# A change to a kernel

A Trainium2 kernel in Tile. Each change is traced through the code before it is run; then its result is given, and at the end why.

## The inputs

From the reference program:

~~~python
D_MODEL = 1024
BATCH = 1
SEQ = 2048
DEPTH = 1
CHUNK = 64
Q_BLOCK = 128
MEM_LEN = 256
FOX_HEAD_DIM = 64
FOX_WIDTH = 3 * D_MODEL // 8
FOX_HEADS = FOX_WIDTH // FOX_HEAD_DIM
MLSTM_HEADS = 4
MLSTM_WIDTH = 3 * D_MODEL // 8
MLSTM_HEAD_DIM = MLSTM_WIDTH // MLSTM_HEADS
MEM_HEADS = 4
MEM_WIDTH = D_MODEL // 4
MEM_HEAD_DIM = MEM_WIDTH // MEM_HEADS
MIX_WIDTH = FOX_WIDTH + MLSTM_WIDTH + MEM_WIDTH
CONV_WIDTH = 4
LN_EPS = 1e-5
DEEPNORM_ALPHA = (2.0 * DEPTH) ** 0.25
DEEPNORM_BETA = (8.0 * DEPTH) ** -0.25
IN_SPLITS = (FOX_WIDTH, FOX_WIDTH, FOX_WIDTH, FOX_HEADS, FOX_WIDTH,
             MLSTM_WIDTH, MLSTM_WIDTH, MLSTM_WIDTH, MLSTM_HEADS, MLSTM_HEADS, MLSTM_WIDTH, MLSTM_WIDTH,
             MEM_WIDTH, MEM_WIDTH)
IN_COLS = sum(IN_SPLITS)
kernel_name = "fox_mlstm_memory_hybrid_deepnorm"
_first_inputs = setup_inputs
~~~

The reference program's inputs, by name, type and shape:

~~~text
x: float32 [1, 2048, 1024]
mem: float32 [1, 256, 1024]
w_in: float32 [1, 1024, 3982]
fox_f_bias: float32 [1, 6]
mlstm_conv_w: float32 [1, 4, 768]
mlstm_conv_b: float32 [1, 768]
mlstm_i_bias: float32 [1, 4]
mlstm_f_bias: float32 [1, 4]
mlstm_norm_g: float32 [1, 384]
w_mem_kv: float32 [1, 1024, 512]
w_out: float32 [1, 1024, 1024]
ln_g: float32 [1, 1024]
ln_b: float32 [1, 1024]
~~~

## The kernel

This version passes the check below.

~~~python
import math
from contextlib import ExitStack
import numpy as np
import concourse.bass as bass
import concourse.tile as tile
from concourse import mybir
from concourse.masks import make_identity
from concourse._compat import with_exitstack
F32 = mybir.dt.float32
F32R = mybir.dt.float32r
BF16 = mybir.dt.bfloat16
AF = mybir.ActivationFunctionType
ALU = mybir.AluOpType
AX = mybir.AxisListType
PSUM = bass.MemoryType.PSUM
DRAM = bass.MemoryType.DRAM
P = 128
D = 1024
T = 2048
KT = D // P
BLK = 512
NBLK = T // BLK
FH, FD = 6, 64
LH, LD = 4, 96
LW = LH * LD
MH = 4
NMEM = 256
EPS = 1e-5
ALPHA = 2.0 ** 0.25
NEG = -1e30
KAPPA_INV = 4.0 * math.sqrt(LD)
O_FQ, O_FK, O_FV, O_FF, O_FZ = 0, 384, 768, 1152, 1158
O_MQ, O_MK, O_MV, O_MI, O_MF, O_MO, O_MZ = 1542, 1926, 2310, 2694, 2698, 2702, 3086
O_RQ, O_RZ = 3470, 3726
def _cols():
    r = lambda a, n: list(range(a, a + n))
    groups = [r(O_FF, 6) + r(O_MF, 4) + r(O_MI, 4) + r(O_RZ, 256)]
    groups += [r(O_RQ, 128), r(O_RQ + 128, 128)]
    groups += [r(O_MQ + 128 * j, 128) for j in range(3)]
    groups += [r(O_MK + 128 * j, 128) for j in range(3)]
    rows = r(O_MV, LW) + r(O_MO, LW) + r(O_MZ, LW)
    groups += [rows[288 * j:288 * (j + 1)] for j in range(4)]
    for p in range(FH // 2):
        for h in (2 * p, 2 * p + 1):
            groups.append(r(O_FQ + 64 * h, 64) + r(O_FK + 64 * h, 64))
        groups.append(r(O_FV + 128 * p, 128) + r(O_FZ + 128 * p, 128))
    return groups
GROUPS = _cols()
G_GATE, G_RQ, G_LQK, G_LROW, G_FOX = 0, 1, 3, 9, 13
MGROUPS = [list(range(0, 128)), list(range(128, 256)), list(range(256, 512))]
def _offsets(groups):
    off, o = [], 0
    for g in groups:
        off.append(o)
        o += KT * len(g)
    return off, o
W_OFF, W_TOT = _offsets(GROUPS)
M_OFF, M_TOT = _offsets(MGROUPS)
@with_exitstack
def kernel_body(ctx: ExitStack, tc: tile.TileContext, xt, x, wg, memt, wm, wo, cw, gb, ng, lg, lb, out):
    nc = tc.nc
    PE, ACT, DVE, POOL, SP = nc.tensor, nc.scalar, nc.vector, nc.gpsimd, nc.sync
    def pool(name, bufs, space=None):
        kw = {"space": space} if space is not None else {}
        return ctx.enter_context(tc.tile_pool(name=name, bufs=bufs, **kw))
    cp = pool("const", 1)
    sp = pool("sb", 2)
    pp = pool("ps", 1, PSUM)
    dp = pool("dram", 1, DRAM)
    BUFS = dict(x=16, raw=3, w=5, kb=5, qb=3, v=8, p=2, ph=2, pl=3, acc=2, ot=1, zs=4, tz=2, y=2,
                ta=6, cst=2, st=2, mx=2, pj=2, o=1, ms=1, sm=3, gs=6)
    n = [0]
    def sb(shape, dt, tag, name=None):
        n[0] += 1
        return sp.tile(shape, dt, tag=tag, name=f"{name or tag}_{n[0]}", bufs=BUFS[tag])
    def ps(tag):
        n[0] += 1
        return pp.tile([P, 512], F32, tag=tag, name=f"{tag}_{n[0]}", bufs=BUFS[tag])
    def const(shape, dt, name):
        return cp.tile(shape, dt, tag=name, name=name)
    def dram(shape, dt, name):
        return dp.tile(shape, dt, tag=name, name=name)
    mm = PE.matmul
    def dma(out, in_):
        fix = lambda a: a.bitcast(F32) if a.dtype == F32R else a
        SP.dma_start(out=fix(out), in_=fix(in_))
    ident = const([P, P], F32, "ident")
    make_identity(nc, ident)
    ident_r = const([P, P], F32R, "ident_r")
    DVE.tensor_copy(ident_r, ident)
    ident_b = const([P, P], BF16, "ident_b")
    DVE.tensor_copy(ident_b, ident)
    stack2 = const([P, 64], F32, "stack2")
    DVE.tensor_tensor(stack2, ident[:, 0:64], ident[:, 64:128], op=ALU.add)
    twos = const([P, 1], F32, "twos")
    POOL.memset(twos, 2.0)
    mrow_b = const([P, P], BF16, "mrow_b")
    POOL.memset(mrow_b, 0.0)
    POOL.affine_select(mrow_b, mrow_b, pattern=[[-1, P]], compare_op=ALU.is_ge, fill=NEG, base=0,
                       channel_multiplier=1)
    mcol_b = const([P, 2, P], BF16, "mcol_b")
    POOL.memset(mcol_b[:, 0, :], NEG)
    POOL.memset(mcol_b[:, 1, :], 0.0)
    POOL.affine_select(mcol_b[:, 1, :], mcol_b[:, 1, :], pattern=[[1, P]], compare_op=ALU.is_ge, fill=NEG,
                       base=0, channel_multiplier=-1)
    ones_c = const([FH, 1], F32, "ones_c")
    POOL.memset(ones_c, 1.0)
    mhalf = const([P, LH], F32, "mhalf")
    POOL.memset(mhalf, -0.5)
    gb_sb = const([P, 14], F32, "gb_sb")
    dma(out=gb_sb, in_=gb.partition_broadcast(P))
    ng_sb = const([P, LW], F32, "ng_sb")
    cw_sb = const([P, 6, 5], F32, "cw_sb")
    zero_r = const([2, NMEM], F32R, "zero_r")
    POOL.memset(zero_r.bitcast(F32), 0.0)
    tail = const([P, 6, 3], F32, "tail")
    POOL.memset(tail, 0.0)
    cc = const([FH, 1], F32, "ccarry")
    POOL.memset(cc, 0.0)
    mcar = const([LH, 1], F32, "mcarry")
    POOL.memset(mcar, 0.0)
    NKM, NQM = 5, 3
    KMB = [const([P, BLK], F32R, f"km{i}") for i in range(NKM)]
    QMB = [const([P, BLK], F32R, f"qm{i}") for i in range(NQM)]
    for t_ in KMB + QMB:
        POOL.memset(t_.bitcast(F32)[64:68, :], 1.0)
    rot = {"k": 0, "q": 0}
    def km_next():
        rot["k"] += 1
        return KMB[(rot["k"] - 1) % NKM]
    def qm_next():
        rot["q"] += 1
        return QMB[(rot["q"] - 1) % NQM]
    qk_scr = [dram([2 * LW, BLK], F32, f"qk_scr{b}") for b in range(NBLK)]
    row_scr = [dram([P, LH * 97 + 2 * LW], F32, f"row_scr{t}") for t in range(T // P)]
    c_scr = [dram([FH, 2, BLK], F32, f"c_scr{b}") for b in range(NBLK)]
    m_scr = [dram([LH, BLK], F32, f"m_scr{b}") for b in range(NBLK)]
    d_scr = [dram([LH, 4], F32, f"d_scr{b}") for b in range(NBLK)]
    y_scr = [dram([BLK, D], F32, f"y_scr{b}") for b in range(NBLK)]
    km_scr = {}
    kb_scr = {}
    v_scr = {}
    def split(raw, dst_hi, dst_lo):
        ACT.copy(dst_hi, raw)
        DVE.tensor_tensor(dst_lo, raw, dst_hi.bitcast(F32), op=ALU.subtract)
    def load_w(src, off, ncol):
        hi, lo = [], []
        nk = 8 if ncol == 128 else 4
        for k0 in range(0, KT, nk):
            raw = sb([P, 1152], F32, "raw")
            dma(out=raw[:, 0:nk * ncol], in_=src[:, off + k0 * ncol:off + (k0 + nk) * ncol])
            h = sb([P, 1152], F32R, "w", "wh")
            l = sb([P, 1152], F32R, "w", "wl")
            split(raw[:, 0:nk * ncol], h[:, 0:nk * ncol], l[:, 0:nk * ncol])
            hi.append(h)
            lo.append(l)
        def acc(part, k):
            t_ = (hi if part == 0 else lo)[k // nk]
            return t_[:, (k % nk) * ncol:(k % nk + 1) * ncol]
        return acc
    xs = {}
    def load_x(b):
        hi, lo = [], []
        for k0 in range(0, KT, 2):
            raw = sb([P, 1152], F32, "raw")
            dma(out=raw[:, 0:1024], in_=xt[b, :, k0 * BLK:(k0 + 2) * BLK])
            h = sb([P, 1024], F32R, "x", "xh")
            l = sb([P, 1024], F32R, "x", "xl")
            split(raw[:, 0:1024], h, l)
            hi.append(h)
            lo.append(l)
        xs[b] = lambda part, k: (hi if part == 0 else lo)[k // 2][:, (k % 2) * BLK:(k % 2 + 1) * BLK]
    PASSES = ((0, 0), (0, 1), (1, 0))
    def proj_cols(w, xa, nfree=BLK):
        t_ = ps("pj")
        for k in range(KT):
            for i, (a, b) in enumerate(PASSES):
                mm(t_[:, 0:nfree], w(a, k), xa(b, k), start=(k == 0 and i == 0), stop=(k == KT - 1 and i == 2))
        return t_
    def proj_rows(w, xa, c0, dst):
        for k in range(KT):
            for i, (a, b) in enumerate(PASSES):
                mm(dst, xa(a, k)[:, c0:c0 + P], w(b, k), start=(k == 0 and i == 0), stop=(k == KT - 1 and i == 2))
    def make_q(src):
        qm, qb = qm_next(), sb([P, BLK], F32R, "qb")
        ACT.activation(qm[0:64, :], src, AF.Copy, scale=0.125)
        DVE.scalar_tensor_tensor(qb[64:128, :], src, 0.125, qm[0:64, :].bitcast(F32), op0=ALU.mult,
                                 op1=ALU.subtract)
        dma(out=qb[0:64, :], in_=qm[0:64, :])
        return qm, qb
    def make_k(src, nk, lo_part):
        km, kb = km_next(), sb([P, BLK], F32R, "kb")
        ACT.copy(kb[64:128, 0:nk], src)
        if lo_part:
            ACT.copy(km[0:64, 0:nk], src)
            DVE.tensor_tensor(kb[0:64, 0:nk], src, km[0:64, 0:nk].bitcast(F32), op=ALU.subtract)
        else:
            DVE.tensor_tensor(kb[0:64, 0:nk], src, kb[64:128, 0:nk].bitcast(F32), op=ALU.subtract)
            dma(out=km[0:64, 0:nk], in_=kb[64:128, 0:nk])
        return km, kb
    def att_max(it):
        qm, ks, diag = it["qm"], it["ks"], it["diag"]
        npc = len(ks)
        m4 = sb([P, 4], F32, "sm", "m4")
        if not diag:
            km = ks[0][0]
            for s2 in range(2):
                t_ = ps("mx")
                for s in range(2):
                    mm(t_[:, s * 256:(s + 1) * 256], qm[0:64, (2 * s2 + s) * P:(2 * s2 + s + 1) * P],
                       km[0:64, 0:NMEM], start=True, stop=True)
                DVE.tensor_reduce(m4[:, 2 * s2:2 * s2 + 2], t_.rearrange("p (s k) -> p s k", s=2), axis=AX.X,
                                  op=ALU.max)
        else:
            mp = sb([P, 4, NBLK], F32, "sm", "mp")
            for s in range(4):
                for i, (km, kb, nk) in enumerate(ks):
                    dg = i == npc - 1
                    t_ = ps("mx")
                    ncol = (s + 1) * P if dg else BLK
                    w_ = max(256, ncol)
                    mm(t_[:, 0:w_], qm[0:66, s * P:(s + 1) * P], km[0:66, 0:w_], start=True, stop=not dg)
                    if dg:
                        mm(t_[:, s * P:(s + 1) * P], ident_b, mrow_b, start=False, stop=True)
                    DVE.reduce_max(mp[:, s, i:i + 1], t_[:, 0:ncol], axis=AX.X)
            if npc > 1:
                DVE.reduce_max(m4, mp[:, :, 0:npc], axis=AX.X)
            else:
                m4 = mp[:, :, 0]
        r8 = sb([P, 2, 4], F32R, "sm", "r8")
        DVE.tensor_scalar(r8[:, 0, :], m4, -1.0, None, op0=ALU.mult)
        DVE.scalar_tensor_tensor(r8[:, 1, :], m4, -1.0, r8[:, 0, :].bitcast(F32), op0=ALU.mult, op1=ALU.subtract)
        t_ = ps("ms")
        PE.transpose(t_.bitcast(F32R)[0:8, 0:P], r8.rearrange("p a b -> p (a b)"), ident_r)
        rr = sb([8, P], F32R, "sm", "rr")
        DVE.tensor_copy(rr, t_[0:8, 0:P])
        for i in range(2):
            dma(out=qm[66 + i:67 + i, :], in_=rr[4 * i:4 * i + 4, :])
    def att_sum(it):
        qm, qb, ks, diag, vget = it["qm"], it["qb"], it["ks"], it["diag"], it["v"]
        o = ps("o")
        chunks = []
        for i in reversed(range(len(ks))):
            km, kb, nk = ks[i]
            dg = diag and i == len(ks) - 1
            for j in range(nk // P):
                chunks.append((km, kb, j, i, min(j * P, 256) if dg else 0, dg))
        hold = diag and len(ks) == 1
        acc = None
        for ci, (km, kb, j, i, q0, dg) in enumerate(chunks):
            nq = BLK - q0
            last = ci == len(chunks) - 1
            st = ps("st")
            kc = slice(j * P, (j + 1) * P)
            mm(st[:, 0:nq], km[0:68, kc], qm[0:68, q0:BLK], start=True, stop=False)
            if dg and j < 3:
                mm(st[:, 0:P], ident_b, mcol_b[:, 1, :], start=False, stop=False)
            elif dg:
                mm(st[:, 0:256], ident_b, mcol_b.rearrange("p a b -> p (a b)"), start=False, stop=False)
            mm(st[:, 0:nq], kb[:, kc], qb[:, q0:BLK], start=False, stop=True)
            p_ = sb([P, BLK], F32, "acc" if ci == 0 else "p")
            ph = sb([P, BLK], F32R, "ph")
            pl = sb([P, BLK], F32R, "pl")
            ACT.activation(p_[:, 0:nq], st[:, 0:nq], AF.Exp)
            ACT.copy(ph[:, 0:nq], p_[:, 0:nq])
            DVE.tensor_tensor(pl[:, 0:nq], p_[:, 0:nq], ph[:, 0:nq].bitcast(F32), op=ALU.subtract)
            v_ = vget(i, j)
            mm(o[:, q0:BLK], v_, ph[:, 0:nq], start=(ci == 0), stop=False)
            if hold and ci == 0:
                held = (v_, pl)
            else:
                mm(o[:, q0:BLK], v_, pl[:, 0:nq], start=False, stop=last and not hold)
            if ci == 0:
                acc = p_
            else:
                POOL.tensor_tensor(acc[:, q0:BLK], acc[:, q0:BLK], p_[:, 0:nq], op=ALU.add)
        if hold:
            mm(o, held[0], held[1], start=False, stop=True)
        ot = sb([P, BLK], F32, "ot")
        ACT.copy(ot, o)
        t_ = ps("ms")
        for s in range(4):
            mm(t_[:, s * 64:(s + 1) * 64], ot[:, s * P:(s + 1) * P], stack2, start=True, stop=True)
        for s in range(4):
            mm(t_[:, 256 + s:257 + s], acc[:, s * P:(s + 1) * P], twos, start=True, stop=True)
        rec = sb([P, 4], F32, "sm", "rec")
        DVE.reciprocal(rec, t_[:, 256:260])
        yt = it["y"]
        DVE.tensor_tensor(yt, t_[:, 0:256].rearrange("p (s d) -> p s d", s=4),
                          rec.unsqueeze(2).broadcast_to([P, 4, 64]), op=ALU.mult)
        DVE.tensor_tensor(yt, yt, it["zs"], op=ALU.mult)
    def put_y(b, col, ytile, w_):
        dma(out=y_scr[b][:, col:col + w_].rearrange("(s p) c -> p s c", p=P), in_=ytile)
    def gates(hf, g14):
        f10 = g14[:, :, 0:10]
        def small(name):
            return sb([P, 8, 10], F32, "gs", name)
        nx, ax, e, z2, h_ = (small(s) for s in ("nx", "ax", "e", "z2", "hh"))
        z = ax
        DVE.tensor_scalar(nx, f10, 0.0, None, op0=ALU.min)
        DVE.scalar_tensor_tensor(ax, f10, -1.0, f10, op0=ALU.mult, op1=ALU.max)
        ACT.activation(e, ax, AF.Exp, scale=-1.0)
        DVE.tensor_scalar(z, e, 2.0, None, op0=ALU.add)
        DVE.reciprocal(z2, z)
        DVE.tensor_tensor(z, e, z2, op=ALU.mult)
        DVE.tensor_tensor(z2, z, z, op=ALU.mult)
        DVE.tensor_scalar(h_, z2, 1.0 / 17.0, None, op0=ALU.mult)
        for d_ in (15, 13, 11, 9, 7, 5, 3):
            DVE.scalar_tensor_tensor(h_, h_, 1.0 / d_, z2, op0=ALU.add, op1=ALU.mult)
        DVE.scalar_tensor_tensor(h_, h_, 1.0, z, op0=ALU.add, op1=ALU.mult)
        res = []
        lsps = []
        for bi in range(2):
            lsp = sb([P, 4, 68], F32, "tz", "lsp")
            bs = slice(4 * bi, 4 * bi + 4)
            POOL.memset(lsp, 0.0)
            DVE.scalar_tensor_tensor(lsp[:, :, 0:6], h_[:, bs, 0:6], -2.0, nx[:, bs, 0:6], op0=ALU.mult, op1=ALU.add)
            DVE.scalar_tensor_tensor(lsp[:, :, 32:36], h_[:, bs, 6:10], -2.0, nx[:, bs, 6:10], op0=ALU.mult,
                                     op1=ALU.add)
            DVE.tensor_copy(lsp[:, :, 64:68], g14[:, bs, 10:14])
            lsps.append(lsp)
        for bi in range(2):
            b = 2 * hf + bi
            lsp = lsps[bi]
            t_ = ps("ms")
            for s in range(4):
                PE.transpose(t_[0:68, s * P:(s + 1) * P], lsp[:, s, :], ident)
            crow = sb([FH, BLK], F32, "ta", "crow")
            DVE.tensor_tensor_scan(crow, ones_c.broadcast_to([FH, BLK]), t_[0:6, :], cc, op0=ALU.mult, op1=ALU.add)
            DVE.tensor_copy(cc, crow[:, BLK - 1:BLK])
            nch = sb([FH, BLK], F32R, "ta", "nch")
            ncl = sb([FH, BLK], F32R, "ta", "ncl")
            DVE.tensor_scalar(nch, crow, -1.0, None, op0=ALU.mult)
            DVE.scalar_tensor_tensor(ncl, crow, -1.0, nch.bitcast(F32), op0=ALU.mult, op1=ALU.subtract)
            dma(out=c_scr[b][:, 0, :], in_=nch)
            dma(out=c_scr[b][:, 1, :], in_=ncl)
            v3 = lambda a: a.rearrange("p (c t) -> p c t", t=P)
            ends = lambda a: v3(a)[:, :, P - 1:P]
            bc = lambda a: a.broadcast_to([LH, 4, P])
            qrow = sb([P, BLK], F32, "ta", "qrow")
            POOL.memset(qrow, 0.0)
            lf = sb([LH, BLK], F32, "ta", "lf")
            ACT.copy(lf, t_[32:36, :])
            br = sb([LH, BLK], F32, "ta", "br")
            for s in range(4):
                cs = slice(s * P, (s + 1) * P)
                DVE.tensor_tensor_scan(br[:, cs], ones_c[0:LH].broadcast_to([LH, P]), lf[:, cs], 0.0, op0=ALU.mult,
                                       op1=ALU.add)
            ii = lf
            ACT.copy(ii, t_[64:68, :])
            ar = qrow[0:4, :]
            DVE.tensor_tensor(ar, ii, br, op=ALU.subtract)
            ml = lf
            for s in range(4):
                cs = slice(s * P, (s + 1) * P)
                DVE.tensor_tensor_scan(ml[:, cs], ar[:, cs], ar[:, cs], -3e38, op0=ALU.max, op1=ALU.max)
            mc = sb([LH, 5, 1], F32, "sm", "mc")
            DVE.tensor_copy(mc[:, 0, :], mcar)
            DVE.tensor_tensor_scan(mc[:, 1:5, 0], ends(ml)[:, :, 0], ends(br)[:, :, 0], mc[:, 0, :], op0=ALU.max,
                                   op1=ALU.add)
            DVE.tensor_copy(mcar, mc[:, 4, :])
            mt = ml
            DVE.tensor_tensor(v3(mt), v3(ml), bc(mc[:, 0:4, :]), op=ALU.max)
            DVE.tensor_tensor(v3(qrow[32:36, :]), bc(mc[:, 0:4, :]), v3(mt), op=ALU.subtract)
            DVE.scalar_tensor_tensor(qrow[64:68, :], br, -1.0, mt, op0=ALU.mult, op1=ALU.subtract)
            DVE.tensor_tensor(v3(qrow[96:100, :]), v3(ar), bc(ends(mt)), op=ALU.subtract)
            nm = br
            DVE.tensor_scalar(nm, mt, -1.0, None, op0=ALU.mult)
            dma(out=m_scr[b][:, :], in_=nm)
            de = sb([LH, 4], F32, "sm", "de")
            DVE.tensor_tensor(de, mc[:, 0:4, 0], ends(mt)[:, :, 0], op=ALU.subtract)
            ACT.activation(de, de, AF.Exp)
            dma(out=d_scr[b][:, :], in_=de)
            t2 = ps("ms")
            for s in range(4):
                PE.transpose(t2[:, s * P:(s + 1) * P], qrow[:, s * P:(s + 1) * P], ident)
            t2v = t2.rearrange("p (s q c) -> p s q c", s=4, q=4)
            acol = cp.tile([P, 4, 4], F32, tag=f"acol{b % 2}", name=f"acol{b}")
            exq = cp.tile([P, 4, 3, 4], F32, tag=f"exq{b % 2}", name=f"exq{b}")
            DVE.tensor_copy(acol, t2v[:, :, 0, 0:4])
            ACT.activation(exq, t2v[:, :, 1:4, 0:4], AF.Exp)
            dec = cp.tile([P, LH, 4], F32, tag=f"dec{b % 2}", name=f"dec{b}")
            dma(out=dec.rearrange("p h c -> p (h c)"),
                         in_=d_scr[b].rearrange("h c -> (h c)").unsqueeze(0).broadcast_to([P, LH * 4]))
            res.append((acol, exq, dec))
        return res
    cstate = [None]
    c0 = sb([LD, LH, 97], F32, "cst")
    POOL.memset(c0, 0.0)
    cstate[0] = c0
    def ml_cols(j, b, w):
        t_ = proj_cols(w, xs[b])
        u = sb([P, 516], F32, "ta", "u")
        DVE.tensor_copy(u[:, 0:3], tail[:, j, :])
        ACT.copy(u[:, 3:515], t_)
        DVE.tensor_copy(tail[:, j, :], u[:, 512:515])
        v_ = sb([P, 516], F32, "ta", "cv")
        ACT.activation(v_[:, 0:512], t_, AF.Identity, scale=cw_sb[:, j, 3:4], bias=cw_sb[:, j, 4:5])
        for i in range(3):
            DVE.scalar_tensor_tensor(v_[:, 0:512], u[:, i:i + 512], cw_sb[:, j, i:i + 1], v_[:, 0:512], op0=ALU.mult,
                                     op1=ALU.add)
        ACT.activation(u[:, 0:512], v_[:, 0:512], AF.Tanh, scale=0.5)
        DVE.scalar_tensor_tensor(v_[:, 0:512], u[:, 0:512], 1.0, v_[:, 0:512], op0=ALU.add, op1=ALU.mult)
        dma(out=qk_scr[b][j * P:(j + 1) * P, :], in_=v_[:, 0:512])
    def ml_rows(g, tt, w):
        b, s = tt // 4, tt % 4
        t_ = ps("pj")
        proj_rows(w, xs[b], s * P, t_[:, 0:288])
        lo_, hi_ = 288 * g, 288 * (g + 1)
        stg = sb([P, 292], F32, "tz", "stg")
        a, e = max(lo_, 0), min(hi_, LW)
        if a < e:
            nh = (e - a) // LD
            h0 = a // LD
            vv = stg[:, 0:nh * 97].rearrange("p (h e) -> p h e", e=97)
            POOL.memset(vv[:, :, 96:97], 1.0)
            ACT.copy(vv[:, :, 0:96], t_[:, 0:nh * LD].rearrange("p (h e) -> p h e", e=LD))
            dma(out=row_scr[tt][:, h0 * 97:(h0 + nh) * 97], in_=stg[:, 0:nh * 97])
        a, e = max(lo_, LW), min(hi_, 2 * LW)
        if a < e:
            c = slice(a - lo_, e - lo_)
            o_ = sb([P, 292], F32, "tz", "stg")
            ACT.activation(o_[:, 0:e - a], t_[:, c], AF.Tanh, scale=0.5)
            DVE.tensor_scalar(o_[:, 0:e - a], o_[:, 0:e - a], 0.5, 0.5, op0=ALU.mult, op1=ALU.add)
            dma(out=row_scr[tt][:, 388 + a - LW:388 + e - LW], in_=o_[:, 0:e - a])
        a, e = max(lo_, 2 * LW), min(hi_, 3 * LW)
        if a < e:
            c = slice(a - lo_, e - lo_)
            o_ = sb([P, 292], F32, "tz", "stg")
            ACT.activation(o_[:, 0:e - a], t_[:, c], AF.Tanh, scale=0.5)
            DVE.scalar_tensor_tensor(o_[:, 0:e - a], o_[:, 0:e - a], 1.0, t_[:, c], op0=ALU.add, op1=ALU.mult)
            dma(out=row_scr[tt][:, 772 + a - 2 * LW:772 + e - 2 * LW], in_=o_[:, 0:e - a])
    def ml_chunk(tt, cols):
        b, s = tt // 4, tt % 4
        acol, exq, dec = cols
        qk = sb([LD, 8, P], F32, "raw", "qk")
        dma(out=qk, in_=qk_scr[b][:, s * P:(s + 1) * P].rearrange("(m d) t -> d m t", d=LD))
        rw = sb([P, 1156], F32, "raw", "rows")
        dma(out=rw, in_=row_scr[tt][:, :])
        dd = sb([P, LH, P], F32, "ta", "dd")
        dma(out=dd, in_=m_scr[b][:, s * P:(s + 1) * P].unsqueeze(0).broadcast_to([P, LH, P]))
        vv = rw[:, 0:388].rearrange("p (h e) -> p h e", e=97)
        so = rw[:, 388:772].rearrange("p (h e) -> p h e", e=LD)
        gz = rw[:, 772:1156]
        for h in range(LH):
            ACT.activation(dd[:, h, :], dd[:, h, :], AF.Exp, bias=acol[:, s, h:h + 1])
        POOL.affine_select(dd, dd, pattern=[[0, LH], [1, P]], compare_op=ALU.is_ge, fill=0.0, base=0,
                           channel_multiplier=-1)
        st = ps("st")
        for h in range(LH):
            mm(st[:, h * P:(h + 1) * P], qk[:, 4 + h, :], qk[:, h, :], start=True, stop=True)
        DVE.tensor_tensor(dd, st.rearrange("p (h t) -> p h t", h=LH), dd, op=ALU.mult)
        kt = ps("ms")
        for h in range(LH):
            PE.transpose(kt[:, h * LD:(h + 1) * LD], qk[:, 4 + h, :], ident[0:LD, 0:LD])
        kr = sb([P, LH, LD], F32, "ta", "kr")
        ACT.copy(kr.rearrange("p h d -> p (h d)"), kt[:, 0:LW])
        vw = sb([P, LH, 97], F32, "ta", "vw")
        POOL.tensor_tensor(vw, vv, exq[:, s, 2, :].unsqueeze(2).broadcast_to([P, LH, 97]), op=ALU.mult)
        a1 = ps("mx")
        for h in range(LH):
            mm(a1[:, h * 97:(h + 1) * 97], dd[:, h, :], vv[:, h, :], start=True, stop=True)
        a2 = ps("mx")
        cs = cstate[0]
        for h in range(LH):
            mm(a2[:, h * 97:(h + 1) * 97], qk[:, h, :], cs[:, h, :], start=True, stop=True)
        a3 = ps("ms")
        for h in range(LH):
            mm(a3[0:LD, h * 97:(h + 1) * 97], kr[:, h, :], vw[:, h, :], start=True, stop=True)
        cn = sb([LD, LH, 97], F32, "cst")
        for h in range(LH):
            DVE.scalar_tensor_tensor(cn[:, h, :], cs[:, h, :], dec[0:LD, h, s:s + 1], a3[0:LD, h * 97:(h + 1) * 97],
                                     op0=ALU.mult, op1=ALU.add)
        cstate[0] = cn
        nd = sb([P, LH, 97], F32, "ta", "nd")
        ACT.copy(nd.rearrange("p h e -> p (h e)"), a1[:, 0:388])
        for h in range(LH):
            DVE.scalar_tensor_tensor(nd[:, h, :], a2[:, h * 97:(h + 1) * 97], exq[:, s, 0, h:h + 1], nd[:, h, :],
                                     op0=ALU.mult, op1=ALU.add)
        ab = sb([P, LH, 1], F32, "sm", "ab")
        DVE.scalar_tensor_tensor(ab, nd[:, :, 96:97], -1.0, nd[:, :, 96:97], op0=ALU.mult, op1=ALU.max)
        rc = sb([P, LH, 1], F32, "sm", "rc")
        DVE.scalar_tensor_tensor(ab, exq[:, s, 1, :].unsqueeze(2), KAPPA_INV, ab, op0=ALU.mult, op1=ALU.max)
        DVE.reciprocal(rc, ab)
        st6 = sb([P, LH, 6], F32, "sm", "st6")
        mv = sb([P, LH, 2], F32, "sm", "mv")
        hg = so
        for h in range(LH):
            DVE.scalar_tensor_tensor(hg[:, h, :], nd[:, h, 0:LD], rc[:, h, :], so[:, h, :], op0=ALU.mult, op1=ALU.mult)
            DVE.bn_stats(st6[:, h, :], hg[:, h, :])
        for h in range(LH):
            DVE.bn_aggr(mv[:, h, :], st6[:, h, :])
        rs = sb([P, LH], F32, "sm", "rs")
        DVE.tensor_scalar(rs, mv[:, :, 1], EPS, 4.0, op0=ALU.add, op1=ALU.mult)
        rs2 = sb([P, LH], F32, "sm", "rs2")
        POOL.tensor_tensor(rs2, rs, mhalf, op=ALU.pow)
        POOL.tensor_tensor(gz, gz, ng_sb, op=ALU.mult)
        for h in range(LH):
            DVE.tensor_scalar(hg[:, h, :], hg[:, h, :], mv[:, h, 0:1], rs2[:, h:h + 1], op0=ALU.subtract,
                              op1=ALU.mult)
        yl = sb([P, LW], F32, "y", "yl")
        DVE.tensor_tensor(yl, hg.rearrange("p h e -> p (h e)"), gz, op=ALU.mult)
        dma(out=y_scr[b][s * P:(s + 1) * P, LW:2 * LW], in_=yl)
    def mem_setup():
        mh, ml_ = [], []
        for k0 in range(0, KT, 4):
            mraw = sb([P, 1152], F32, "raw")
            dma(out=mraw[:, 0:1024], in_=memt[:, k0 * NMEM:(k0 + 4) * NMEM])
            h = sb([P, 1024], F32R, "x", "mh")
            l = sb([P, 1024], F32R, "x", "mlo")
            split(mraw[:, 0:1024], h, l)
            mh.append(h)
            ml_.append(l)
        xa = lambda part, k: (mh if part == 0 else ml_)[k // 4][:, (k % 4) * NMEM:(k % 4 + 1) * NMEM]
        res = []
        for g in range(2):
            w = load_w(wm, M_OFF[g], 128)
            t_ = proj_cols(w, xa, NMEM)
            for hh in range(2):
                km, kb = make_k(t_[64 * hh:64 * hh + 64, 0:NMEM], NMEM, hh == 0)
                dma(out=km[64:66, 0:NMEM], in_=zero_r)
                h = 2 * g + hh
                km_scr["m", h] = dram([66, NMEM], F32, f"mkm{h}")
                kb_scr["m", h] = dram([P, NMEM], F32, f"mkb{h}")
                dma(out=km_scr["m", h][:, :], in_=km[0:66, 0:NMEM])
                dma(out=kb_scr["m", h][:, :], in_=kb[:, 0:NMEM])
                res.append((km, kb))
        w = load_w(wm, M_OFF[2], 256)
        t_ = ps("pj")
        for c in range(2):
            proj_rows(w, xa, c * P, t_[:, c * 256:(c + 1) * 256])
        vt = []
        for g in range(2):
            v_ = sb([P, 2, 2, P], F32R, "v")
            src = t_.rearrange("p (c g h d) -> p g c h d", c=2, g=2, h=2)[:, g]
            ACT.copy(v_[:, :, :, 0:64], src)
            DVE.tensor_tensor(v_[:, :, :, 64:128], src, v_[:, :, :, 0:64].bitcast(F32), op=ALU.subtract)
            v_scr["m", g] = dram([P, 512], F32, f"mv{g}")
            dma(out=v_scr["m", g][:, :], in_=v_.rearrange("p a b c -> p (a b c)"))
            vt.append(v_)
        return res, vt
    def mem_reload():
        res, vt = [], []
        for h in range(MH):
            km, kb = km_next(), sb([P, BLK], F32R, "kb")
            dma(out=km[0:66, 0:NMEM], in_=km_scr["m", h][:, :])
            dma(out=kb[:, 0:NMEM], in_=kb_scr["m", h][:, :])
            res.append((km, kb))
        for g in range(2):
            v_ = sb([P, 2, 2, P], F32R, "v")
            dma(out=v_.rearrange("p a b c -> p (a b c)"), in_=v_scr["m", g][:, :])
            vt.append(v_)
        return res, vt
    pend = []
    def push(it):
        att_max(it)
        pend.append(it)
        while len(pend) > 1:
            flush1()
    def flush1():
        it = pend.pop(0)
        att_sum(it)
        if it["done"] is not None:
            it["done"]()
    def flush():
        while pend:
            flush1()
    def gate_rows(src, dst, tz):
        ACT.activation(tz, src, AF.Tanh, scale=0.5)
        DVE.scalar_tensor_tensor(dst, tz, 1.0, src, op0=ALU.add, op1=ALU.mult)
    first = [True]
    def half(hf):
        b0 = 2 * hf
        mk, mvt = mem_setup() if hf == 0 else mem_reload()
        wgate = None
        for b in (b0, b0 + 1):
            load_x(b)
            if wgate is None:
                wgate = load_w(wg, W_OFF[G_GATE], len(GROUPS[G_GATE]))
        if first[0]:
            dma(out=ng_sb, in_=ng.partition_broadcast(P))
            dma(out=cw_sb, in_=cw.rearrange("p (j c) -> p j c", j=6))
            first[0] = False
        g14 = sb([P, 8, 14], F32, "gs", "g14")
        mz = {}
        for bi in range(2):
            for g in range(2):
                mz[bi, g] = sb([P, 4, P], F32, "zs")
            for s in range(4):
                t_ = ps("pj")
                proj_rows(wgate, xs[b0 + bi], s * P, t_[:, 0:270])
                DVE.tensor_tensor(g14[:, 4 * bi + s, :], t_[:, 0:14], gb_sb, op=ALU.add)
                tz = sb([P, 256], F32, "tz")
                ACT.activation(tz, t_[:, 14:270], AF.Tanh, scale=0.5)
                for g in range(2):
                    DVE.scalar_tensor_tensor(mz[bi, g][:, s, :], tz[:, g * P:(g + 1) * P], 1.0,
                                             t_[:, 14 + g * P:14 + (g + 1) * P], op0=ALU.add, op1=ALU.mult)
        cols = gates(hf, g14)
        wq = [load_w(wg, W_OFF[G_RQ + g], 128) for g in range(2)]
        for g in range(2):
            for bi in range(2):
                t_ = proj_cols(wq[g], xs[b0 + bi])
                yt = sb([P, 4, P], F32, "y")
                for hh in range(2):
                    qm, qb = make_q(t_[64 * hh:64 * hh + 64, :])
                    km, kb = mk[2 * g + hh]
                    push(dict(qm=qm, qb=qb, ks=[(km, kb, NMEM)], diag=False,
                              v=lambda i, j, hh=hh, g=g: mvt[g][:, j, hh, :],
                              y=yt[:, :, hh * 64:hh * 64 + 64], zs=mz[bi, g][:, :, hh * 64:hh * 64 + 64],
                              done=(lambda b=b0 + bi, g=g, yt=yt: put_y(b, 768 + 128 * g, yt, 128)) if hh else None))
        for j in range(6):
            w = load_w(wg, W_OFF[G_LQK + j], 128)
            for bi in range(2):
                ml_cols(j, b0 + bi, w)
        flush()
        for g in range(4):
            w = load_w(wg, W_OFF[G_LROW + g], 288)
            for tt in range(8):
                ml_rows(g, 8 * hf + tt, w)
        chunk = [0]
        def next_chunk():
            if chunk[0] < 8:
                ml_chunk(8 * hf + chunk[0], cols[chunk[0] // 4])
                chunk[0] += 1
        for pr in range(FH // 2):
            gi = G_FOX + 3 * pr
            w = load_w(wg, W_OFF[gi + 2], 256)
            vt, zs = [], []
            for bi in range(2):
                z_ = sb([P, 4, P], F32, "zs")
                zs.append(z_)
                for s2 in range(2):
                    t_ = ps("pj")
                    for s in range(2):
                        proj_rows(w, xs[b0 + bi], (2 * s2 + s) * P, t_[:, s * 256:(s + 1) * 256])
                    tv = t_.rearrange("p (s c) -> p s c", s=2)
                    v_ = sb([P, 2, 2, P], F32R, "v")
                    src = tv[:, :, 0:128].rearrange("p s (h d) -> p s h d", h=2)
                    ACT.copy(v_[:, :, :, 0:64], src)
                    DVE.tensor_tensor(v_[:, :, :, 64:128], src, v_[:, :, :, 0:64].bitcast(F32), op=ALU.subtract)
                    vt.append(v_)
                    tz = sb([P, 2, P], F32, "tz")
                    gate_rows(tv[:, :, 128:256], z_[:, 2 * s2:2 * s2 + 2, :], tz)
            if hf == 0:
                for i, v_ in enumerate(vt):
                    v_scr[pr, i] = dram([P, 512], F32, f"v_scr{pr}_{i}")
                    dma(out=v_scr[pr, i][:, :], in_=v_.rearrange("p a b c -> p (a b c)"))
                vall = vt
            else:
                old = []
                for i in range(4):
                    v_ = sb([P, 2, 2, P], F32R, "v")
                    dma(out=v_.rearrange("p a b c -> p (a b c)"), in_=v_scr[pr, i][:, :])
                    old.append(v_)
                vall = old + vt
            ys = {}
            for hh in range(2):
                h = 2 * pr + hh
                w = load_w(wg, W_OFF[gi + hh], 128)
                ks = []
                if hf == 1:
                    flush()
                    for b in range(2):
                        km, kb = km_next(), sb([P, BLK], F32R, "kb")
                        dma(out=km[0:66, :], in_=km_scr[h, b][:, :])
                        dma(out=kb, in_=kb_scr[h, b][:, :])
                        ks.append((km, kb, BLK))
                for bi in range(2):
                    b = b0 + bi
                    t_ = proj_cols(w, xs[b])
                    qm, qb = make_q(t_[0:64, :])
                    km, kb = make_k(t_[64:128, :], BLK, False)
                    dma(out=km[64:66, :], in_=c_scr[b][h])
                    if hf == 0:
                        km_scr[h, b] = dram([66, BLK], F32, f"km_scr{h}_{b}")
                        kb_scr[h, b] = dram([P, BLK], F32, f"kb_scr{h}_{b}")
                        dma(out=km_scr[h, b][:, :], in_=km[0:66, :])
                        dma(out=kb_scr[h, b][:, :], in_=kb)
                    ks = ks + [(km, kb, BLK)]
                    if hh == 0:
                        ys[bi] = sb([P, 4, P], F32, "y")
                    push(dict(qm=qm, qb=qb, ks=list(ks), diag=True,
                              v=lambda i, j, hh=hh, va=vall: va[2 * i + j // 2][:, j % 2, hh, :],
                              y=ys[bi][:, :, hh * 64:hh * 64 + 64], zs=zs[bi][:, :, hh * 64:hh * 64 + 64],
                              done=(lambda b=b, pr=pr, yt=ys[bi]: put_y(b, 128 * pr, yt, 128)) if hh else None))
                next_chunk()
                if h % 3 == 2:
                    next_chunk()
        flush()
        while chunk[0] < 8:
            next_chunk()
    half(0)
    half(1)
    lg_sb = sb([P, 1152], F32, "raw", "lg")[:, 0:D]
    lb_sb = sb([P, 1152], F32, "raw", "lb")[:, 0:D]
    dma(out=lg_sb, in_=lg.partition_broadcast(P))
    dma(out=lb_sb, in_=lb.partition_broadcast(P))
    wh, wl = [], []
    for k in range(KT):
        raw = sb([P, 1152], F32, "w", "wraw")
        dma(out=raw[:, 0:D], in_=wo[:, k * D:(k + 1) * D])
        h = sb([P, 1024], F32R, "x", "woh")
        l = sb([P, 1024], F32R, "x", "wol")
        split(raw[:, 0:D], h, l)
        wh.append(h)
        wl.append(l)
    for tt in range(T // P):
        yr = sb([P, 1152], F32, "w", "yr")
        dma(out=yr[:, 0:D], in_=y_scr[tt // 4][(tt % 4) * P:(tt % 4 + 1) * P, :])
        xr = sb([P, 1152], F32, "w", "xr")
        dma(out=xr[:, 0:D], in_=x[tt * P:(tt + 1) * P, :])
        yh = [sb([P, 4, P], F32R, "ph", "yh") for _ in range(2)]
        yl = [sb([P, 4, P], F32R, "pl", "ylo") for _ in range(2)]
        for g in range(2):
            t_ = ps("st")
            for k in range(4):
                PE.transpose(t_[:, k * P:(k + 1) * P], yr[:, (4 * g + k) * P:(4 * g + k + 1) * P], ident)
            tv = t_.rearrange("p (k t) -> p k t", k=4)
            ACT.copy(yh[g], tv)
            DVE.tensor_tensor(yl[g], tv, yh[g].bitcast(F32), op=ALU.subtract)
        ya = lambda part, k: (yh if part == 0 else yl)[k // 4][:, k % 4, :]
        st = sb([P, 2, 6], F32, "sm", "lst")
        zz = xr[:, 0:D]
        for g in range(2):
            t_ = ps("pj")
            cs = slice(g * 512, (g + 1) * 512)
            for k in range(KT):
                for i, (a, b) in enumerate(PASSES):
                    mm(t_, ya(a, k), (wh if b == 0 else wl)[k][:, cs], start=(k == 0 and i == 0),
                       stop=(k == KT - 1 and i == 2))
            DVE.scalar_tensor_tensor(zz[:, cs], zz[:, cs], ALPHA, t_, op0=ALU.mult, op1=ALU.add)
            DVE.bn_stats(st[:, g, :], zz[:, cs])
        mv = sb([P, 2], F32, "sm", "lmv")
        DVE.bn_aggr(mv, st.rearrange("p a b -> p (a b)"))
        va = sb([P, 1], F32, "sm", "lva")
        DVE.tensor_scalar(va, mv[:, 1:2], EPS, None, op0=ALU.add)
        rs = sb([P, 1], F32, "sm", "lrs")
        POOL.tensor_tensor(rs, va, mhalf[:, 0:1], op=ALU.pow)
        DVE.tensor_scalar(zz, zz, mv[:, 0:1], rs, op0=ALU.subtract, op1=ALU.mult)
        POOL.tensor_tensor(zz, zz, lg_sb, op=ALU.mult)
        POOL.tensor_tensor(zz, zz, lb_sb, op=ALU.add)
        dma(out=out[tt * P:(tt + 1) * P, :], in_=zz)
def _layout(inputs):
    f = lambda n: np.asarray(inputs[n])
    x = f("x")[0]
    a = {}
    a["xt"] = np.ascontiguousarray(x.reshape(NBLK, BLK, KT, P).transpose(0, 3, 2, 1)).reshape(NBLK, P, KT * BLK)
    a["x"] = np.ascontiguousarray(x)
    w = f("w_in")[0].reshape(KT, P, -1)
    a["wg"] = np.concatenate([w[:, :, g].transpose(1, 0, 2).reshape(P, -1) for g in GROUPS], axis=1)
    a["memt"] = np.ascontiguousarray(f("mem")[0].reshape(NMEM, KT, P).transpose(2, 1, 0)).reshape(P, KT * NMEM)
    wm = f("w_mem_kv")[0].reshape(KT, P, -1)
    a["wm"] = np.concatenate([wm[:, :, g].transpose(1, 0, 2).reshape(P, -1) for g in MGROUPS], axis=1)
    a["wo"] = np.ascontiguousarray(f("w_out")[0].reshape(KT, P, D).transpose(1, 0, 2)).reshape(P, KT * D)
    cw = np.concatenate([f("mlstm_conv_w")[0], f("mlstm_conv_b")], axis=0)
    a["cw"] = np.ascontiguousarray(cw.reshape(5, 6, P).transpose(2, 1, 0)).reshape(P, 30)
    a["gb"] = np.concatenate([f("fox_f_bias")[0], f("mlstm_f_bias")[0], f("mlstm_i_bias")[0]])
    a["ng"] = np.ascontiguousarray(f("mlstm_norm_g")[0])
    a["lg"] = np.ascontiguousarray(f("ln_g")[0])
    a["lb"] = np.ascontiguousarray(f("ln_b")[0])
    return a
_INS = ["xt", "x", "wg", "memt", "wm", "wo", "cw", "gb", "ng", "lg", "lb"]
def kernel(**inputs):
    import concourse.bacc as _bacc
    from concourse.bass_utils import run_bass_kernel_spmd as _run
    laid = _layout(inputs)
    nc = _bacc.Bacc("TRN2", target_bir_lowering=False, num_devices=1)
    arrays, args = {}, []
    for name in _INS:
        arr = np.ascontiguousarray(laid[name])
        arrays[f"in_{name}_dram"] = arr
        args.append(nc.dram_tensor(f"in_{name}_dram", arr.shape, mybir.dt.from_np(arr.dtype),
                                   kind="ExternalInput").ap())
    args.append(nc.dram_tensor("out_0_dram", (T, D), F32, kind="ExternalOutput").ap())
    with tile.TileContext(nc) as tc:
        kernel_body(tc, *args)
    r = _run(nc, [arrays], core_ids=[0])
    return r.results[0]["out_0_dram"].reshape(1, T, D)
~~~

## The check

Each version is built for the chip and then run in the instruction-level simulator with its race detector on. The run must end, and the outputs must be finite and agree with the reference within bounds. A version can fail by a data race, a semaphore race, a deadlock, NaN or inf, wrong values, a read of memory that it has not written, or a refusal by the build. The simulator fills memory that was never written with NaN and refuses most reads of bytes that still belong to an earlier tile. Tile gives a tile its slot at its first write; tiles of one tag take their slots in the order in which the code first writes them, while other ready work may be reordered; a deadlock over slots is found when the kernel is built. The race detector takes semaphore waits and drains, with what follows from them, as order. Queue order serves between TensorE's matmuls and transposes, except in the row-tile case below; on another engine it does not order a compute instruction's write after an earlier compute instruction's read, whatever the distance. It also counts as data races, when nothing orders them, two engines on one PSUM bank and 32-partition quadrant, reads included; two matmuls from different row tiles of one tiling mode into one bank and quadrant; and two Pool instructions in which different Q7 cores both read or both write the same 16 partitions, the cores being counted from each operand's start partition. A wait on an engine's compute instruction covers its earlier compute instructions. Most reads of SBUF or PSUM bytes last written under another tensor's name are refused, padding included.

## Change 1, to the kernel above

~~~diff
--- before.py
+++ after.py
@@ -67,7 +67,7 @@
     sp = pool("sb", 2)
     pp = pool("ps", 1, PSUM)
     dp = pool("dram", 1, DRAM)
-    BUFS = dict(x=16, raw=3, w=5, kb=5, qb=3, v=8, p=2, ph=2, pl=3, acc=2, ot=1, zs=4, tz=2, y=2,
+    BUFS = dict(x=16, raw=3, w=5, kb=5, qb=3, v=8, p=2, ph=2, pl=3, acc=2, zs=4, tz=2, y=2,
                 ta=6, cst=2, st=2, mx=2, pj=2, o=1, ms=1, sm=3, gs=6)
     n = [0]
     def sb(shape, dt, tag, name=None):
@@ -276,7 +276,7 @@
                 POOL.tensor_tensor(acc[:, q0:BLK], acc[:, q0:BLK], p_[:, 0:nq], op=ALU.add)
         if hold:
             mm(o, held[0], held[1], start=False, stop=True)
-        ot = sb([P, BLK], F32, "ot")
+        ot = sb([P, BLK], F32, "ta", "ot")
         ACT.copy(ot, o)
         t_ = ps("ms")
         for s in range(4):
@@ -375,11 +375,11 @@
             for s in range(4):
                 PE.transpose(t2[:, s * P:(s + 1) * P], qrow[:, s * P:(s + 1) * P], ident)
             t2v = t2.rearrange("p (s q c) -> p s q c", s=4, q=4)
-            acol = cp.tile([P, 4, 4], F32, tag=f"acol{b % 2}", name=f"acol{b}")
-            exq = cp.tile([P, 4, 3, 4], F32, tag=f"exq{b % 2}", name=f"exq{b}")
+            acol = cp.tile([P, 4, 4], F32, tag=f"acol{b}", name=f"acol{b}")
+            exq = cp.tile([P, 4, 3, 4], F32, tag=f"exq{b}", name=f"exq{b}")
             DVE.tensor_copy(acol, t2v[:, :, 0, 0:4])
             ACT.activation(exq, t2v[:, :, 1:4, 0:4], AF.Exp)
-            dec = cp.tile([P, LH, 4], F32, tag=f"dec{b % 2}", name=f"dec{b}")
+            dec = cp.tile([P, LH, 4], F32, tag=f"dec{b}", name=f"dec{b}")
             dma(out=dec.rearrange("p h c -> p (h c)"),
                          in_=d_scr[b].rearrange("h c -> (h c)").unsqueeze(0).broadcast_to([P, LH * 4]))
             res.append((acol, exq, dec))
@@ -568,7 +568,23 @@
     def gate_rows(src, dst, tz):
         ACT.activation(tz, src, AF.Tanh, scale=0.5)
         DVE.scalar_tensor_tensor(dst, tz, 1.0, src, op0=ALU.add, op1=ALU.mult)
-    first = [True]
+    fill = []
+    cols = {}
+    def lcol_group(hf, j):
+        w = load_w(wg, W_OFF[G_LQK + j], 128)
+        for bi in range(2):
+            ml_cols(j, 2 * hf + bi, w)
+    def lrow_group(hf, g):
+        w = load_w(wg, W_OFF[G_LROW + g], 288)
+        for tt in range(8):
+            ml_rows(g, 8 * hf + tt, w)
+    credit = [0.0]
+    def spend(amount):
+        credit[0] += amount
+        while fill and credit[0] >= fill[0][0]:
+            cost, fn = fill.pop(0)
+            credit[0] -= cost
+            fn()
     def half(hf):
         b0 = 2 * hf
         mk, mvt = mem_setup() if hf == 0 else mem_reload()
@@ -577,10 +593,9 @@
             load_x(b)
             if wgate is None:
                 wgate = load_w(wg, W_OFF[G_GATE], len(GROUPS[G_GATE]))
-        if first[0]:
+        if hf == 0:
             dma(out=ng_sb, in_=ng.partition_broadcast(P))
             dma(out=cw_sb, in_=cw.rearrange("p (j c) -> p j c", j=6))
-            first[0] = False
         g14 = sb([P, 8, 14], F32, "gs", "g14")
         mz = {}
         for bi in range(2):
@@ -595,11 +610,14 @@
                 for g in range(2):
                     DVE.scalar_tensor_tensor(mz[bi, g][:, s, :], tz[:, g * P:(g + 1) * P], 1.0,
                                              t_[:, 14 + g * P:14 + (g + 1) * P], op0=ALU.add, op1=ALU.mult)
-        cols = gates(hf, g14)
-        wq = [load_w(wg, W_OFF[G_RQ + g], 128) for g in range(2)]
+        cols[hf] = gates(hf, g14)
+        fill.extend([(FC, lambda j=j: lcol_group(hf, j)) for j in range(6)])
+        fill.extend([(FR, lambda g=g: lrow_group(hf, g)) for g in range(4)])
+        fill.extend([(FM, lambda c=c: ml_chunk(8 * hf + c, cols[hf][c // 4])) for c in range(8)])
         for g in range(2):
+            w = load_w(wg, W_OFF[G_RQ + g], 128)
             for bi in range(2):
-                t_ = proj_cols(wq[g], xs[b0 + bi])
+                t_ = proj_cols(w, xs[b0 + bi])
                 yt = sb([P, 4, P], F32, "y")
                 for hh in range(2):
                     qm, qb = make_q(t_[64 * hh:64 * hh + 64, :])
@@ -608,20 +626,7 @@
                               v=lambda i, j, hh=hh, g=g: mvt[g][:, j, hh, :],
                               y=yt[:, :, hh * 64:hh * 64 + 64], zs=mz[bi, g][:, :, hh * 64:hh * 64 + 64],
                               done=(lambda b=b0 + bi, g=g, yt=yt: put_y(b, 768 + 128 * g, yt, 128)) if hh else None))
-        for j in range(6):
-            w = load_w(wg, W_OFF[G_LQK + j], 128)
-            for bi in range(2):
-                ml_cols(j, b0 + bi, w)
-        flush()
-        for g in range(4):
-            w = load_w(wg, W_OFF[G_LROW + g], 288)
-            for tt in range(8):
-                ml_rows(g, 8 * hf + tt, w)
-        chunk = [0]
-        def next_chunk():
-            if chunk[0] < 8:
-                ml_chunk(8 * hf + chunk[0], cols[chunk[0] // 4])
-                chunk[0] += 1
+            spend(WM)
         for pr in range(FH // 2):
             gi = G_FOX + 3 * pr
             w = load_w(wg, W_OFF[gi + 2], 256)
@@ -683,14 +688,16 @@
                               v=lambda i, j, hh=hh, va=vall: va[2 * i + j // 2][:, j % 2, hh, :],
                               y=ys[bi][:, :, hh * 64:hh * 64 + 64], zs=zs[bi][:, :, hh * 64:hh * 64 + 64],
                               done=(lambda b=b, pr=pr, yt=ys[bi]: put_y(b, 128 * pr, yt, 128)) if hh else None))
-                next_chunk()
-                if h % 3 == 2:
-                    next_chunk()
+                spend(WF[hf])
+        if hf == 0:
+            spend(sum(c for c, f_ in fill[:-8]))
         flush()
-        while chunk[0] < 8:
-            next_chunk()
+    FC, FR, FM = 10.0, 23.0, 4.0
+    WM = 20.0
+    WF = (22.0, 30.0)
     half(0)
     half(1)
+    spend(1e9)
     lg_sb = sb([P, 1152], F32, "raw", "lg")[:, 0:D]
     lb_sb = sb([P, 1152], F32, "raw", "lb")[:, 0:D]
     dma(out=lg_sb, in_=lg.partition_broadcast(P))
~~~

### Trace

1. The hunks, in order.
- `BUFS`: tag `ot` (1 slot) is removed.
- `att_sum`: `ot` moves into tag `ta` (6 slots, up to `[P, 516]` F32).
- `gates`: `acol`, `exq`, `dec` get one tag per block `b` instead of `b % 2`.
- New `fill`, `cols`, `lcol_group`, `lrow_group`, `credit`, `spend`: deferred work touching tags `w`, `raw`, `pj`, `ta`, `tz`, `y`, `xs[...]`.
- `first[0]` becomes `hf == 0`.
- `cols[hf]` is stored; 18 items are queued; the RQ weights load inside the `g` loop; `spend(WM)` follows each `g`.
- The `ml_cols` and `ml_rows` loops, the `flush()` between them, and `next_chunk` are removed.
- `spend(WF[hf])` after each head; `spend(sum(...fill[:-8]))` for `hf == 0`; constants; a final `spend(1e9)`.

2. Names and small hunks. `FC`, `FR`, `FM`, `WM`, `WF` are assigned before `half(0)` is called, so the closures find them. `hf == 0` is true exactly on the first call. The new `const` tags add 2 × (64 + 192 + 64) bytes, while `ot` frees 2048 bytes per partition. `[P, 512]` F32 fits the 516-column `ta` slot. `ot` is written by `ACT.copy(ot, o)` and read by the four `stack2` matmuls that follow; no other `ta` tile is live across that stretch.

3. The credit ledger for half 0. The queue holds 6×10, 4×23, 8×4.
- `spend(20)` after g=0: lcol 0, 1; credit 0.
- After g=1: lcol 2, 3; credit 0.
- h=0: 22, lcol 4, 5; credit 2.
- h=1: 24, lrow 0; credit 1.
- h=2: 23, lrow 1; credit 0.
- h=3: 22 < 23, nothing.
- h=4: 44, lrow 2; credit 21.
- h=5: 43, lrow 3; 20 left, chunks 0 to 4; credit 0.
- `fill` has 3 items, `fill[:-8]` is empty, `spend(0)` runs nothing.
Chunks 5, 6, 7 carry into half 1.

4. Do carried chunks read stale data? All users of `xs[0]`, `xs[1]` run inside half 0. Chunks 5 to 7 read `cols[0][1]`, whose tags are now `acol1`, `exq1`, `dec1`; `gates(1)` writes `acol2`, `acol3`, so nothing overwrites them. The queue is FIFO, so `cstate` passes from chunk to chunk in order, and every chunk follows its lcol and lrow writers of `qk_scr` and `row_scr`. `tail[:, j, :]` is updated for b = 0, 1, then 2, 3.

5. The removed `flush()`. In the passing code the last memory item (g=1, bi=1, hh=1) was summed before the fox loop began. Now `push` leaves it in `pend`: `while len(pend) > 1`. In half 0 its `att_sum` is written only at the first fox `push` (pr=0, hh=0, bi=0). It reads `mz[1, 1]`, `mk[3]`, `mvt[1]`, its `qm`, `qb` and `yt`. Which of these does the fox code reclaim before that point?

6. `km` rotation, half 0. `mem_setup` takes KMB 0 to 3; the first fox `make_k` takes KMB 4. The pending item reads KMB 3, untouched. QMB: eight memory queries take indices 0,1,2,0,1,2,0,1; the fox query takes 2. Tag `kb`: four plus one is 5 slots. Tag `v`: two plus four is 6 of 8. All fit.

7. Tag `zs`, 4 slots. `mz[0,0]`, `mz[0,1]`, `mz[1,0]`, `mz[1,1]` fill them. Items run g=0 (bi 0, 1), then g=1 (bi 0, 1). On entry to the fox loop only `mz[1,1]` still has an unwritten reader. The fox loop takes two `z_` tiles. Slots come from a free pool at first write, and three `mz` tiles are released, so two new tiles find room. If slots rotated strictly, tiles 5 and 6 would reuse the slots of `mz[0,0]` and `mz[0,1]`, also released. Either reading closes it.

8. Tag `y`, 2 slots, half 0. Pending `yt` (A) was first written by the `att_sum` of its hh=0 item. `ys[0]` is first written in a later `att_sum`, after A's `put_y` is written. Within a pair: push(h0,b0) sums the previous pending item; push(h0,b1) writes `ys[0]`; push(h1,b0) writes `ys[1]`; push(h1,b1) sums (h1,b0) and stores `ys[0]`; (h1,b1) stays pending. `ml_chunk` takes `yl = sb([P, LW], F32, "y", "yl")`. In half 0, chunks run only after h=5 (hh=1): `ys[0]` is released, `ys[1]` is live, and `yl` has one slot, freed by its own DMA. No cycle.

9. The ledger for half 1. The queue starts 3×4, then 6×10, 4×23, 8×4.
- g=0: 20, chunks 5, 6, 7; credit 8.
- g=1: 28, lcol 0, 1; credit 8.
- h=0: 38, lcol 2, 3, 4; credit 8.
- h=1: 38, lcol 5, lrow 0; credit 5.
- h=2: 35, lrow 1; credit 12.
- h=3: 42, lrow 2; credit 19.
- h=4: 49, lrow 3; 26 left, chunks 8 to 13; credit 2.
- h=5: 32, chunks 14, 15.

10. Chunks 5 to 7 after g=0 in half 1: `yt` of bi=0 is stored at push(bi1,hh0); `yt` of bi=1 is live; `yl` uses the free slot.
Chunks after h=4 (hh=0): `ys[0]` is written at push(h4,b1); `ys[1]` is first written by the `flush()` at h=5, after the chunks. One slot is live, one serves `yl`. The passing code ran chunks at this point too, and the count is 2 of 2.

11. Half 1 with the pending memory item at pr=0. Before the `if hf == 1: flush()` inside the head loop, the code writes `vt` (4 tiles) and `old` (4 tiles) under tag `v`, `v=8`. The item still pending reads `mvt[1]` through `vget`. Live `v` tiles: `mvt[1]`, four `vt`, four `old`: 9. `mvt[0]` is released, which leaves 7 slots for 8 tiles. The last `old` tile is first written by `dma(out=v_.rearrange(...), in_=v_scr[pr, i][:, :])`, and needs `mvt[1]` released, which needs the pending `att_sum`, written later in `flush()`.

12. Is that a cycle, given that other ready work may be reordered? The pending `att_sum` needs `st`, `p`, `ph`, `pl`, `acc`, `o`, `ta`, `ms`; none is a `v` tile. `load_w` for `gi + hh` lies between, on tags `raw` and `w`, unused by `att_sum`. The same shape arises at pr=1 and pr=2 in the passing code: pending (h1,b1) reads all 8 `vall` tiles while the next pair's 8 `v` tiles are written ahead of `flush()`. There the matmuls of `att_sum` wait on no stalled tile, so they are scheduled and release the slots. The new case is milder, and `att_sum` shares no tag with the stalled DMA.

13. New tag coupling: `ot` in `ta`. `ta` tiles written in code before a pending `att_sum` belong to `ml_cols` or `ml_chunk`; `ot` must follow them. Those may wait on `y` for `yl`, but step 10 found a free slot, and their `w`, `raw`, `pj` needs do not depend on `v`. At pr=0 the lcol 0, 1 tiles precede the `v` writes. With 288 columns `load_w` takes 4 `w` tiles of 5, the previous `w` fully consumed. KMB in half 1: the pending item is flushed before `km_next()`.

14. Weighing. No step found a fault. The riskiest new access is the ninth live `v` tile against the pending `mvt[1]` read; the reorderable `att_sum`, free of `v` first writes, closes it. A build-time slot deadlock is the residual risk. The forecast is a pass.

Verdict before the run: it passes the check (chance of passing: 66 in 100).

### Result

The version passed the check.

## Why change 1 passed

A near version deadlocked:

~~~text
DeadlockException: Deadlock detected!
Tile wl_586_3350 (needed by I-3352, InstTensorTensor from kernel.py::145) is waiting for a slot of tag 'w' of pool 'sb' (bufs=5); all of that tag's slots are held by wh_530_3155, wh_582_3343, wh_585_3349, wl_531_3156, wl_583_3344.
Tile raw_702_3955 (needed by I-3956, InstDMACopy from kernel.py::86) is waiting for a slot of tag 'raw' of pool 'sb' (bufs=3); all of that tag's slots are held by raw_584_3347, raw_648_3763, raw_699_3949.
Tile pj_593_3419 (needed by I-3420, InstMatmult from kernel.py::183) is waiting for a slot of tag 'pj' of pool 'ps' (bufs=2); all of that tag's slots are held by pj_587_3353, pj_590_3386.
[cut]
~~~

From that version to this one (the hunks that bear on the fault; 3 others are left out):

~~~diff
--- before.py
+++ after.py
@@ -627,5 +627,5 @@
                               y=yt[:, :, hh * 64:hh * 64 + 64], zs=mz[bi, g][:, :, hh * 64:hh * 64 + 64],
                               done=(lambda b=b0 + bi, g=g, yt=yt: put_y(b, 768 + 128 * g, yt, 128)) if hh else None))
-                    spend(WM)
+            spend(WM)
         for pr in range(FH // 2):
             gi = G_FOX + 3 * pr
@@ -689,11 +689,11 @@
                               y=ys[bi][:, :, hh * 64:hh * 64 + 64], zs=zs[bi][:, :, hh * 64:hh * 64 + 64],
                               done=(lambda b=b, pr=pr, yt=ys[bi]: put_y(b, 128 * pr, yt, 128)) if hh else None))
-                    spend(WF[hf][bi])
+                spend(WF[hf])
         if hf == 0:
             spend(sum(c for c, f_ in fill[:-8]))
         flush()
     FC, FR, FM = 10.0, 23.0, 4.0
-    WM = 8.0
-    WF = ((8.0, 12.0), (16.0, 20.0))
+    WM = 20.0
+    WF = (22.0, 30.0)
     half(0)
     half(1)
~~~

Tag `w` was the place most likely to break. Deferred groups call `load_w` while other weights may still have readers to come, and `w=5`. By the code, `nk = 8 if ncol == 128 else 4`: a 128-column load holds 2 tiles, a 288-column load holds 4. This version places `spend(WM)` and `spend(WF[hf])` after the `bi` loop, so every `proj_cols(w, ...)` on the current weights is written before a deferred load begins, and 4 of 5 slots suffice.

The near version spends inside that loop: `spend(WF[hf][bi])`. A `lrow_group` after `bi` = 0 then needs 4 tiles while the head's 2 still await the `bi` = 1 projection: 6 against 5. The message shows this count. The pair `wh_530_3155`, `wl_531_3156` and three tiles of a later load (`wh_582_3343`, `wl_583_3344`, `wh_585_3349`) hold all five slots, and `wl_586_3350` waits.

The cycle closes through `pj`. The rule, from Tile: tiles of one tag are first written in code order. `pj_587_3353` and `pj_590_3386`, numbered straight after that load and three apart, as `ml_rows` numbers its tiles for `g` = 1 or 3, hold both slots while `pj_593_3419` waits, and they need the missing `wl`; the `bi` = 1 `pj` tile comes later, so the head's pair is never released. The printed part of the message does not name that last tile; the link follows from the code order. The build found the cycle, so no program resulted.

On a chip. No chip run of this version is shown, and a pass in the simulator leaves that open.

The trace in hindsight. Step 13 decided it: "`load_w` takes 4 `w` tiles of 5, the previous `w` fully consumed". The trace gave this one sentence and did not tie it to the indentation of `spend`; step 14 ranked the ninth `v` tile as riskiest instead. The ledgers of steps 3 and 9 recount correctly.

Step 12 is false in "shares no tag with the stalled DMA": the DMA writes a `v` tile and `att_sum` reads `mvt[1]`, also tag `v`. What holds is that `att_sum` first-writes no `v` tile. Step 12's list of what `att_sum` needs also omits tag `sm`, which `rec` takes. Step 13 is false in giving the earlier `ta` tiles to `ml_cols` or `ml_chunk` alone: `gates` and the earlier `ot` tiles use `ta` too. Step 12 also leaned on the passing code's same shape, and step 7 checked two readings of slot choice. The result settles that the `v`, `zs` and `y` pressure builds without a cycle.

To carry over. When a change interleaves deferred work into a loop, count at each insertion point the tiles of a tag that still have readers written later, add the tiles the inserted work must hold at once, and compare with `bufs`. An excess deadlocks when the later reader must first write a tile of a tag whose slots the stalled work holds.
